# A change to a kernel

A Trainium2 kernel in raw Bass. Each change is traced through the code before it is run; then its result is given, and at the end why.

## The inputs

From the reference program:

~~~python
D_MODEL = 1024
BATCH = 1
SEQ = 512
DEPTH = 2
N_BRANCHES = 4
BRANCH_WIDTH = D_MODEL // 2
D_FF = 2816
ROPE_THETA = 10000.0
NORM_EPS = 1e-6
M2_HEAD_DIM = 64
M2_HEADS = BRANCH_WIDTH // M2_HEAD_DIM
M2_GROUPS = 2
M2_STATE = 64
M2_CONV = 4
M2_CHUNK = 128
M2_CONV_DIM = BRANCH_WIDTH + 2 * M2_GROUPS * M2_STATE
M2_IN = BRANCH_WIDTH + M2_CONV_DIM + M2_HEADS
S5_GROUP = 16
S5_GROUPS = BRANCH_WIDTH // S5_GROUP
S5_STATE = 64
S5_IN = BRANCH_WIDTH
DSA_HEAD_DIM = 64
DSA_HEADS = BRANCH_WIDTH // DSA_HEAD_DIM
DSA_IDX_HEADS = 4
DSA_IDX_DIM = 64
DSA_TOPK = 256
DSA_QBLOCK = 128
DSA_IN = 3 * BRANCH_WIDTH + DSA_IDX_HEADS * DSA_IDX_DIM + DSA_IDX_DIM + DSA_IDX_HEADS
HG_HEADS = 4
HG_KDIM = 128
HG_VDIM = BRANCH_WIDTH // HG_HEADS
HG_CHUNK = 32
HG_IN = 2 * HG_HEADS * HG_KDIM + 2 * BRANCH_WIDTH
D_IN = M2_IN + S5_IN + DSA_IN + HG_IN
IN_SPLITS = [M2_IN, M2_IN + S5_IN, M2_IN + S5_IN + DSA_IN]
kernel_name = "hybrid_gated_ssd_s5_dsa_hgrn2_macaron"
~~~

The reference program's inputs, by name, type and shape:

~~~text
x: float32 [1, 512, 1024]
positions: int32 [1, 512]
ffn1_norm: float32 [2, 1024]
ffn1_w1: float32 [2, 1024, 2816]
ffn1_w3: float32 [2, 1024, 2816]
ffn1_w2: float32 [2, 2816, 1024]
mix_norm: float32 [2, 1024]
w_in: float32 [2, 1024, 5708]
w_gate: float32 [2, 1024, 4096]
w_branch: float32 [2, 4, 512, 1024]
w_out: float32 [2, 1024, 1024]
m2_conv_w: float32 [2, 4, 768]
m2_conv_b: float32 [2, 768]
m2_dt_bias: float32 [2, 8]
m2_a_log: float32 [2, 8]
m2_d: float32 [2, 8]
m2_norm: float32 [2, 512]
s5_lam_re: float32 [2, 32, 64]
s5_lam_im: float32 [2, 32, 64]
s5_b_re: float32 [2, 32, 64, 16]
s5_b_im: float32 [2, 32, 64, 16]
s5_c_re: float32 [2, 32, 16, 64]
s5_c_im: float32 [2, 32, 16, 64]
s5_d: float32 [2, 512]
s5_log_dt: float32 [2, 32]
s5_w_glu: float32 [2, 512, 1024]
dsa_q_norm: float32 [2, 64]
dsa_k_norm: float32 [2, 64]
hg_gamma: float32 [2, 512]
hg_norm: float32 [2, 512]
ffn2_norm: float32 [2, 1024]
ffn2_w1: float32 [2, 1024, 2816]
ffn2_w3: float32 [2, 1024, 2816]
ffn2_w2: float32 [2, 2816, 1024]
~~~

## The kernel

This version passes the check below. Parts that the changes do not touch are left out, as marked.

~~~python
import math
import numpy as np
import concourse.bass as bass
from concourse import mybir
from contextlib import ExitStack
DEPTH, SEQ, DM, DFF = 2, 512, 1024, 2816
BW = DM // 2
P = 128
KT = DM // P
NB = SEQ // P
BT = BW // P
EPS = 1e-6
# ... lines 13 to 27 left out
FFN_LOTS = 2 * FF_TILES + KT * len(THIRDS)
ORDER = (1, 2, 0, 3)
TURN = {g: i for i, g in enumerate(ORDER)}
# ... lines 31 to 36 left out
def script():
    def lots(*kinds):
        return [("lot", k, i) for k, n in kinds for i in range(n)]
# ... lines 40 to 46 left out
        out, total, used = [], sum(step[0] != "merge" for step in fill), 0
        for i, step in enumerate(steps):
            upto = (i + 1) * total // len(steps)
            out += [step] + take(fill, upto - used)
            used = upto
        return out
    def merges(g, a=0, b=KT // 2):
        return [step for pair in range(a, b)
                for step in (("gate", g, 2 * pair), ("gate", g, 2 * pair + 1), ("branch", g, pair), ("merge", g, pair))]
    def topk(b, first, to):
# ... lines 57 to 64 stand in the diff
    s += [("glu", 3), ("glu_end", 2), ("glu_mul", 3)] + topk(1, 2, 4) + [("pair", "v", 2), ("m2_decay",), ("glu_end", 3)]
    fill = merges(1) + lots(("xbc", 6), ("z", 4))
    s += take(fill, 2) + [("att_start",), ("m2_dt",)] + topk(1, 4, 6) + take(fill, 2)
    picks = topk(1, 6, 8) + topk(2, 0, 8) + topk(3, 0, 8)
    late = []
    for u in range(PAIRS):
        some, picks = picks[:PICKS_BY_PAIR[u]], picks[PICKS_BY_PAIR[u]:]
        s += [("att", u)] + late + some + [("m2_conv", i) for i in CONVS_BY_PAIR.get(u, ())]
        step = take(fill, LOTS_BY_PAIR[u])
        late = [x for x in step if x[0] == "merge"]
# ... lines 75 to 82 left out
    s += [("lot", "hf", 2), ("m2_square",), ("lot", "hf", 3), ("hg_init",), ("hg_gates", 0, 0), ("lot", "hq", 0), ("m2_norm",), ("lot", "hq", 1)]
    s += [("hg_gates", 0, 1), ("m2_end",), ("lot", "hq", 2), ("lot", "hq", 3), ("hg_start",), ("hg_gates", 0, 2)]
    fill = [("lot", "hg", 0), ("pair", "hv", 2)] + [("lot", "hg", i) for i in (1, 2, 3)] + merges(0)
# ... lines 86 to 96 left out
def mix_lots():
    lots = []
    for step in SCRIPT:
        if step[0] == "lot":
# ... lines 101 to 105 left out
        elif step[0] in ("glu", "out"):
# ... lines 107 to 111 left out
MIX_LOTS = len(MIX)
NLOT = 2 * FFN_LOTS + MIX_LOTS
MIX0, FFN2_0 = FFN_LOTS, FFN_LOTS + MIX_LOTS
def outputs_of(kind):
    return 2 if kind == "glu" or kind.startswith("branch") else 1
# ... lines 117 to 121 left out
for _i, (_kind, _j) in enumerate(MIX):
    if _kind in ("v", "hv") and _j % 2 == 0:
        USED_AT[MIX0 + _i] += 1
        assert all((MIX0 + _i + _l * NLOT) % 4 != 3 for _l in range(DEPTH)), (_kind, _j, (MIX0 + _i) % 4)
LOT_AT = {MIX[_i]: MIX0 + _i for _i in range(MIX_LOTS)}
def out_at(kind, i, half=0):
    return OUT0[LOT_AT[(kind, i)]] + half
# ... lines 129 to 134 left out
CON_SIZES = dict(ident=128, upper=512, blk=128, hgmask=128, hgreset=512, tvec=64, cnz=64, eye16=16,
# ... lines 136 to 144 left out
X_AT, H_AT, RING_AT = 0, 8, 24
MERGED_AT, YHL_AT, ARENA_AT = 48, 56, 64
CON_OFF = 97 * TILE + 96
def trunk(nc, x_in, positions, w_lots, par_in, s5_in, con_in, gamma_in, out, s5_taps, s5_ud):
# ... lines 149 to 151 left out
    AFT = ACT
    ctx = ExitStack()
    with ctx:
# ... lines 155 to 158 left out
        h_hi = at("h_hi", [P, KT, SEQ], f32r, H_AT)
        h_lo = at("h_lo", [P, KT, SEQ], f32r, H_AT + 8)
# ... lines 161 to 185 left out
        ident, ones = C("ident"), C("upper", P, 2 * P)
# ... lines 187 to 234 left out
        da_v = at("da_v", [P, NB, BW], f32, A + 21)
# ... lines 236 to 241 left out
        m2_xdt = at("m2_xdt", [P, NB, BW], f32, A)
# ... lines 243 to 262 left out
        hv = at("hv", [P, NB, BW], f32, A + 12)
# ... lines 264 to 267 left out
        x_nat = at("x_nat", [P, NB, DM], f32, ARENA_AT)
# ... lines 269 to 272 left out
        o_nat = at("o_nat", [P, NB, DM], f32, ARENA_AT)
        banks = nc.alloc_psum_tensor("bank", [P, 8, SEQ], f32)
        bank = [banks[:, i] for i in range(8)]
        STREAM = """raw_in0 raw_in1 raw_in2 raw_in3 hi_done lo_done out_done free0 free1 free2 free3 par_in sq_done
            sq_used sq_sums rstd_ready h_hi_done h_done silu_done gated_done g_hi_done g_done""".split()
        MIXED = """normed_ready h_step mg_hi_done mg_done s5_in s5_step s5_args s5_powers s5_phase s5_rot
            s5_aj s5_ca_ready s5_mag_ready s5_gen s5_tap_psum s5_tap_done s5_tap_d s5_tap_out s5_w_psum s5_w_done
            s5_u_out s5_u_in s5_bu s5_bu_used s5_state s5_taps_in s5_y s5_y2_act s5_y2_dve s5_back s5_y_used m2_zs
            gel_hi_done gel_done glu_y_done y_hi_done y_done small_psum small_done merge_used da_sq da_ms
            da_ln da_rms da_shifted da_rope da_rot_done da_rel da_relu da_score da_logit da_max da_exp da_rec da_prob
# ... lines 283 to 286 left out
        ONCE = """act_seq dve_seq pool_seq mix_clear c_con c_ones c_rest c_freq c_x0 c_x1 c_x2 c_x3 c_pos c_gam p_x p_xt
            p_ang p_trig p_gam1 p_seq e_x e_o e_od e_out""".split()
        S = {}
# ... lines 290 to 297 left out
        OUT = Outputs()
        IN_SLOT = [[sum((n + l * NLOT) % 4 == s for l in range(layer) for n in range(NLOT)) for s in range(4)]
                   for layer in range(DEPTH)]
        def out_at(kind, i, half=0):
            return OUT[LOT_AT[(kind, i)]] + half
        def LOT(n):
            return OUT.layer * NLOT + n
# ... lines 305 to 313 left out
        def wait_out(eng, t):
            eng.wait_ge(S["out_done"], t + 1)
        def wait_taken(eng, t):
            t0, it = t if isinstance(t, tuple) else (t, 0)
            if isinstance(t, tuple) or t >= 0:
                eng.wait_ge(S["free%d" % (t0 % 4)], it + (t0 // 4 + 1))
        def split_hi(act, n0, it=0):
            if isinstance(it, int) and n0 >= NLOT and OUT.layer == DEPTH - 1:
                return
            s = slot(n0)
            if n0 >= 4:
                act.wait_ge(S["out_done"], USED_AT[n0 - 4] + 4 * it + OUT.layer * OUT0[NLOT])
            act.wait_ge(S["raw_in%d" % s], 16 * (it + (n0 // 4 + 1 + IN_SLOT[OUT.layer][s])))
            act.activation(w_hi[:, s], raw[:, s], AFT.Copy).then_inc(S["hi_done"], 1)
        def split_lo(eng, n0, it=0):
            if isinstance(it, int) and n0 >= NLOT and OUT.layer == DEPTH - 1:
                return
            s = slot(n0)
            eng.wait_ge(S["hi_done"], 4 * it + (n0 + 1 + OUT.layer * NLOT))
            eng.tensor_tensor(w_lo[:, s], raw[:, s], w_hi[:, s].bitcast(f32), SUB).then_inc(S["lo_done"], 1)
        GAIN = ("ffn1_norm", "mix_norm", "ffn2_norm", "ffn1_norm")
        H_RAW = (0, KT, 3 * KT, 4 * KT)
        def y_bank(f, e):
            return bank[4 + 2 * f + e][:, :].rearrange("p (j t o) -> p j t o", t=S5_Q, o=16)
        def y_columns(f, e):
            y = s5_y2[:, :, P * f:P * (f + 1)].rearrange("p t (j e o) -> p e j t o", e=2, o=16)
# ... lines 340 to 345 stand in the diff
            def __init__(self, eng, sem):
                self.eng, self.sem, self.n = eng, sem, 0
            def do(self, ins):
                self.n += 1
                ins.then_inc(self.sem, 1)
                return self.n
            def need(self, n):
                self.eng.wait_ge(self.sem, n)
        @block.tensor
        def _(pe):
            def gemm(n0, it, xh, xl, nk, k0=0, t0=None, ready=None):
                s, t0 = slot(n0), OUT[n0] if t0 is None else t0
                begin(n0, it, t0)
                for k in range(nk):
                    if ready is not None:
                        pe.wait_ge(S[ready[0]], ready[1] + k + 1)
                    m = passes(bank[t0 % 4], s, k0 + k, xh, xl, k, nk)
                m.then_inc(S["out_done"], 1)
            def begin(n0, it, t0):
                pe.wait_ge(S["lo_done"], it * 4 + (n0 + 1 + OUT.layer * NLOT))
                if t0 >= 4:
                    pe.wait_ge(S["free%d" % (t0 % 4)], it + t0 // 4)
# ... lines 368 to 371 left out
            def gemm_first(n0, xh, xl, ready, base):
                for n in (n0, n0 + 1):
                    begin(n, 0, OUT[n])
                for k in range(KT):
                    pe.wait_ge(S[ready], base + k + 1)
                    for n in (n0, n0 + 1):
                        m = passes(bank[OUT[n] % 4], slot(n), k, xh, xl, k, KT)
                        if k == KT - 1:
                            m.then_inc(S["out_done"], 1)
            def gemm_tokens(n0, cols, lots=1):
                s, w = slot(n0), P * lots
                pe.wait_ge(S["lo_done"], LOT(n0 + lots))
                per = NB // lots
                for b in range(NB):
                    t = OUT[n0] + b // per
                    if b % per == 0:
                        pe.wait_ge(S["free%d" % (t % 4)], t // 4)
# ... lines 389 to 391 left out
                    for k in range(KT):
                        pe.matmul(o, h_hi[:, k, tok], wh[:, :, k], start=(k == 0), stop=False)
                        pe.matmul(o, h_lo[:, k, tok], wh[:, :, k], start=False, stop=False)
                        m = pe.matmul(o, h_hi[:, k, tok], wl[:, :, k], start=False, stop=(k == KT - 1))
                    if b % per == per - 1:
                        m.then_inc(S["out_done"], 1)
# ... lines 398 to 402 left out
                    pe.wait_ge(S["s5_w_done"], len(S5_W_TURNS[0]))
                pe.matmul(bank[6][:, :], ones, sq_sum[:, :], start=True, stop=True).then_inc(S["sq_sums"], 1)
            def ffn(which, nb):
                n, g0 = nb, G(which)
                for th, J in enumerate(THIRDS):
                    if th == 0:
                        start = OUT.layer == which == 0
                        if start:
                            first_lots()
                        else:
# ... lines 413 to 426 stand in the diff
                    n, g0 = n + 2 * J, g0 + J
                    if OUT.layer == DEPTH - 1 and which == 1 and th == len(THIRDS) - 1:
                        for j in range(KT):
                            gemm(n + j, 0, g_hi, g_lo, J, ready=("g_done", g0 - J) if j == 0 else None)
                            if j:
                                out_turn(j - 1, OUT[n + j - 1])
                        out_turn(KT - 1, OUT[n + KT - 1])
                        return
                    with pe.Fori(0, 2) as it:
                        for j in range(4):
                            gemm(n + j, it, g_hi, g_lo, J, ready=("g_done", g0 - J) if j == 0 else None)
# ... lines 438 to 440 left out
            def x_turn(c):
                pe.wait_ge(S["c_x%d" % c], 16)
                for i in (2 * c, 2 * c + 1):
                    for b in range(NB):
                        m = pe.transpose(bank[i][:, P * b:P * (b + 1)], x_nat[:, b, P * i:P * (i + 1)], ident)
                    m.then_inc(S["p_x"], 1)
            def first_parts(n, k0, k1):
                for k in range(k0, k1):
                    pe.wait_ge(S["h_done"], k + 1)
                    m = passes(bank[n], n, k, h_hi, h_lo, k, KT)
                return m
            def first_lots():
# ... lines 453 to 460 stand in the diff
                for k in range(4, KT):
                    for n in range(2):
                        m = first_parts(n, k, k + 1)
                        if k == KT - 1:
                            m.then_inc(S["out_done"], 1)
            def out_turn(i, t):
                wait_taken(pe, t)
# ... lines 468 to 474 stand in the diff
                for st in range(S5_TILES):
                    q, jt = st % 4, st // 4
                    for c in range(2):
                        m = pe.matmul(bank[4][32 * q:32 * q + 32, P * jt:P * (jt + 1)], s5_bbp[:, c, st],
                                      s5_ca[:, c, st, 0:S5_Q], start=(c == 0), stop=(c == 1))
                m.then_inc(S["s5_tap_psum"], 1)
            def gemm_h(n, ready=None):
# ... lines 482 to 494 stand in the diff
                    if k < KT - 1:
                        m.then_inc(S["h_step"], 1)
                    if k == 1:
                        norm_sums(1)
            def lot(kind, i):
                n = LOT_AT[(kind, i)]
                gemm_h(n, ready=("h_done", H(2 * KT)) if n == MIX0 + 4 else None)
            def out(i):
                n = LOT_AT[("out", i)]
                if i == 0:
                    gemm_first(n, mg_hi, mg_lo, "mg_done", 0)
                elif i > 1:
                    gemm(n, 0, mg_hi, mg_lo, KT)
# ... lines 508 to 511 left out
            def glu(i):
                n = LOT_AT[("glu", i)]
                for half in range(2):
                    gemm(n, 0, gel_hi, gel_lo, BT, k0=4 * half, t0=OUT[n] + half,
                         ready=("gel_done", 0) if i == half == 0 else None)
            def turn_small():
                wait_taken(pe, out_at("ks", 0))
                pe.wait_ge(S["s5_w_done"], 8)
                for b in range(NB):
                    m = pe.transpose(bank[7][:, 16 * b:16 * b + 12], small_t[64:76, P * b:P * (b + 1)],
                                     C("ident")[64:76, 64:76])
# ... lines 523 to 525 left out
            def branch(g, pair):
# ... lines 527 to 531 left out
                for half in range(2):
                    gemm(n, 0, y_hi, y_lo, BT, k0=BT * half, t0=OUT[n] + half, ready=None if half else ready)
            def s5_w_(phase):
                if phase == 0:
                    pe.wait_ge(S["s5_gen"], 1)
                for j in S5_W_TURNS[phase]:
# ... lines 538 to 541 left out
                    for i in range(4):
                        m = pe.transpose(bank[S5_W_BANK[j]][:, P * i:P * (i + 1)], s5_pre[:, j // 4, 4 * (j % 4) + i],
                                         ident)
# ... lines 545 to 555 left out
            def s5_out(phase):
# ... lines 557 to 576 left out
            def s5_back():
                for f in range(2):
                    pe.wait_ge(S["s5_y2_act"], f + 1)
                    pe.wait_ge(S["s5_y2_dve"], f + 1)
                    for t in range(S5_Q):
                        for a in range(2):
                            r = slice(64 * a, 64 * a + 64)
                            m = pe.transpose(bank[4 + 2 * f + a][:, S5_CH * t:S5_CH * (t + 1)],
                                             s5_y2[r, t, P * f:P * (f + 1)], ident[r, r])
                    m.then_inc(S["s5_back"], 1)
            def s5_end():
# ... lines 588 to 594 left out
            def da_square(g):
                pass
            def da_rope(g, a, b):
# ... lines 598 to 606 left out
            def da_index(b):
                if b == 1:
                    pe.wait_ge(S["s5_y_used"], 4)
                    wait_taken(pe, out_at("ks", 0))
                    wait_taken(pe, out_at("qi", 1))
# ... lines 612 to 629 left out
            def turn(u, e):
# ... lines 631 to 641 left out
                for j in range(b + 1):
                    m = pe.transpose(turn_bank(u, e)[:, P * j:P * (j + 1)], da_p[:, v % 4, P * j:P * (j + 1)], ident)
# ... lines 644 to 679 left out
            def m2_acs(phase):
# ... lines 681 to 686 left out
                else:
                    pe.wait_ge(S["m2_acs_hi"], 3)
                    for b in range(NB):
                        m = pe.transpose(bank[5][:, 8 * b:8 * b + 8], acs_p[0:8, P * b:P * (b + 1)],
                                         C("ident")[0:8, 0:8])
                    m.then_inc(S["m2_acs_turn"], 1)
            def m2_prep(phase):
# ... lines 694 to 696 left out
                if phase in (1, 2):
                    for b in range(2 * phase - 2, 2 * phase):
                        if b >= 2:
                            pe.wait_ge(S["m2_xdt_done"], b - 1)
                        for i in range(4):
                            m = pe.transpose(bank[6 + b % 2][:, P * i:P * (i + 1)], m2_xc[i][:, P * b:P * (b + 1)],
                                             ident)
# ... lines 704 to 762 left out
            def hg_products(h):
# ... lines 764 to 772 left out
                for j in range(NB):
                    t = slice(P * j, P * (j + 1))
                    m = pe.transpose(bank[5][:, t], scr[:, 3, t], ident)
# ... lines 776 to 798 left out
            def hg_norm(h):
                pe.wait_ge(S["hg_o"], NB * (h + 1))
                for j in range(NB):
                    m = pe.transpose(bank[7][:, P * j:P * (j + 1)], he[:, h % 2, 1, P * j:P * (j + 1)], ident)
# ... lines 803 to 805 left out
            STEPS = dict(lot=lot, pair=pair, turn_small=turn_small, out=out, out_start=out_start, glu=glu, glu_mul=glu_mul, glu_end=glu_end,
                         gate=gate, branch=branch, merge=merge, da_square=da_square,
                         quad=quad, s5_w=s5_w_, s5_in=s5_in_, s5_out=s5_out, s5_back=s5_back,
                         s5_end=s5_end, da_norm=da_norm, da_rope=da_rope, da_index=da_index, da_topk=da_topk, att_start=att_start,
# ... lines 810 to 827 left out
        def _(sp):
            turns, upper, freq = P, CON_AT["blk"], CON_AT["invfreq"]
            def load_lot(layer, n):
                s = (layer * NLOT + n) % 4
                sp.dma_start(raw[:, s].rearrange("p k m -> p (k m)"), w_lots[layer * NLOT + n]) \
                  .then_inc(S["raw_in%d" % s], 16)
            def load_par(layer):
                sp.dma_start(par[:, :], par_in[layer]).then_inc(S["par_in"], 16)
            def load_x(c):
                cols = slice(2 * P * c, 2 * P * (c + 1))
                sp.dma_start(x_nat[:, :, cols], x_in.rearrange("(b p) m -> p b m", p=P)[:, :, cols]) \
                  .then_inc(S["c_x%d" % c], 16)
            sp.dma_start(con[:, 0:turns], con_in[:, 0:turns]).then_inc(S["c_con"], 16)
# ... lines 841 to 849 left out
            sp.dma_start(con[:, turns:upper], con_in[:, turns:upper]).then_inc(S["c_ones"], 16)
            sp.dma_start(pos_i[:, :], positions.partition_broadcast(P)).then_inc(S["c_pos"], 16)
            sp.dma_start(con[:, freq:NCON], con_in[:, freq:NCON]).then_inc(S["c_freq"], 16)
            sp.dma_start(gam[:, :, :], gamma_in).then_inc(S["c_gam"], 16)
            for layer in range(DEPTH):
                OUT.layer = layer
                def ring(first, to):
                    with sp.Fori(first, to) as it:
                        for n in range(4):
                            sp.wait_ge(S["lo_done"], it * 4 + LOT(n - 3))
                            sp.dma_start(raw[:, slot(n)].rearrange("p k m -> p (k m)"),
                                         w_lots[layer * NLOT + it * 4 + n]).then_inc(S["raw_in%d" % slot(n)], 16)
                def lot_after(n):
                    sp.wait_ge(S["lo_done"], LOT(n - 3))
                    load_lot(layer, n)
                def halves_across(g):
                    wait_taken(sp, out_at("qk"[g], 3))
                    for i in range(4):
                        to, of = slice(32 * i, 32 * i + 32), slice(32 * (i ^ 1), 32 * (i ^ 1) + 32)
                        sp.dma_start(da_s[to].rearrange("p j s -> p (j s)"),
                                     da_qk[of, 4 * g:4 * g + 4].rearrange("p j s -> p (j s)")).then_inc(S["da_shifted"], 16)
                if layer:
                    sp.wait_ge(S["lo_done"], LOT(4))
                    sp.wait_ge(S["mix_clear"], 1)
                ring(1, 3)
                if layer == 0:
                    sp.dma_start(con[:, upper:freq], con_in[:, upper:freq]).then_inc(S["c_rest"], 16)
                sp.dma_start(s5_bc[:, :, :, :].rearrange("p a b c -> p (a b c)"), s5_in[layer, :, 0:1024]) \
                  .then_inc(S["s5_in"], 16)
                sp.dma_start(s5_bp[:, :, :, :].rearrange("p a b c -> p (a b c)"), s5_in[layer, :, 1024:2048]) \
                  .then_inc(S["s5_in"], 16)
                ring(3, MIX0 // 4)
                sp.wait_ge(S["s5_tap_d"], 4)
                taps = s5_taps.rearrange("i (j g) c -> g i j c", g=8)
                for g in range(8):
                    sp.dma_start(taps[g], s5_tap[16 * g:16 * g + 16]).then_inc(S["s5_tap_out"], 16)
                ring(MIX0 // 4, MIX0 // 4 + 2)
                sp.wait_ge(S["s5_tap_out"], 16 * 8)
                sp.wait_ge(S["out_done"], OUT[MIX0])
                for i in range(S5_Q):
                    sp.dma_start(s5_t[16 * i:16 * i + 16], s5_taps[:, :, P - 16 * i:2 * P - 16 * i]) \
                      .then_inc(S["s5_taps_in"], 16)
                turn = FFN2_0 // 4 + 3
                for i in range(4):
                    wait_taken(sp, out_at("u", i))
                    sp.dma_start(s5_ud[P * i:P * (i + 1)], s5_uc[:, i]).then_inc(S["s5_u_out"], 16)
                next_lot = MIX0 // 4 * 4 + 8
                sp.wait_ge(S["s5_u_out"], 16 * 4)
                u_by_step = s5_ud.rearrange("(g i) t c -> t i g c", i=16)
                for t in range(S5_Q):
                    if t % 4 == 0:
                        lot_after(next_lot + t // 4)
# ... lines 902 to 912 stand in the diff
                for n in (2, 3):
                    lot_after(next_lot + n)
                ring(MIX0 // 4 + 6, turn)
                sp.wait_ge(S["h_done"], H(H_RAW[2] + KT))
                if layer < DEPTH - 1:
                    load_par(layer + 1)
                ring(turn, NLOT // 4)
                for n in range(NLOT // 4 * 4, NLOT):
                    lot_after(n)
                for n in range(NLOT, NLOT + 4 if layer < DEPTH - 1 else NLOT):
# ... lines 923 to 934 stand in the diff
                split_lo(pool, LOT_AT[(kind, i)] + 4)
            seq = Order(pool, S["pool_seq"])
            def s5_products(out, x0, y0, x1, y1, op):
                tmp = s5_tmp[:, 0:math.prod(out.shape[1:])]
                tmp = tmp.rearrange("p (a b c) -> p a b c", a=out.shape[1], b=out.shape[2]) if len(out.shape) == 4 \
                    else tmp.rearrange("p (a b) -> p a b", a=out.shape[1])
                seq.do(pool.tensor_tensor(out, x0, y0, MUL))
                seq.need(seq.do(pool.tensor_tensor(tmp, x1, y1, MUL)))
                seq.need(seq.do(pool.tensor_tensor(out, out, tmp, op)))
            def s5_matrices():
# ... lines 945 to 970 left out
            def mixing():
                pool.wait_ge(S["lo_done"], LOT(MIX0 + 4))
                for step in SCRIPT:
                    if step[0] == "lot":
# ... lines 975 to 978 left out
                    elif step[0] == "quad":
                        pool.wait_ge(S["lo_done"], LOT(LOT_AT[step[1:]] + 5))
                        for i in range(1, 4):
                            after(step[1], i)
                    elif step[0] in ("glu", "out"):
# ... lines 984 to 995 left out
        def _(act):
# ... lines 997 to 999 left out
            def tile_of(r, i, t):
# ... lines 1001 to 1003 left out
                act.activation(h_hi[:, i], x[:, i], AFT.Copy, scale=PC(GAIN[r], i)).then_inc(S["h_hi_done"], 1)
# ... lines 1005 to 1011 left out
            def rstd_of(r):
                act.wait_ge(S["sq_sums"], R(r + 1))
                chain(act.activation(rstd[:, :], bank[6][:, :], AFT.Ln, scale=1.0 / DM, bias=epsc[:, :]))
                act.activation(rstd[:, :], rstd[:, :], AFT.Exp, scale=-0.5).then_inc(S["rstd_ready"], 1)
            def ffn(which, nb):
# ... lines 1017 to 1021 left out
                for th, J in enumerate(THIRDS):
                    def up(it, ahead=False):
                        for q in range(2):
# ... lines 1025 to 1028 left out
                            act.wait_ge(S["free%d" % (ta % 4)], it + (ta // 4 + 1))
# ... lines 1030 to 1032 left out
                            act.activation(g_hi[:, it * 2 + q], gated[:, q], AFT.Copy).then_inc(S["g_hi_done"], 1)
                    first = start and th == 0
                    if first:
                        up(0, ahead=True)
                    with act.Fori(1 if first else 0, J // 2) as it:
                        up(it)
                    n, g0 = n + 2 * J, g0 + J
                    if which == 0:
                        s5_prepare(2 * th)
                        if OUT.layer == th == 0:
                            trig()
                    if th == len(THIRDS) - 1:
# ... lines 1045 to 1051 stand in the diff
                            tile_of(2 * which + 1, j, (OUT[n + j], 0))
                    else:
                        with act.Fori(0, 2) as it:
                            for j in range(4):
                                split_hi(act, n + j + 4, it)
# ... lines 1057 to 1070 stand in the diff
                act.activation(rope_cos[:, :], ang[:, 1], AFT.Sin, scale=-1.0, bias=half_pi[:, :]) \
                   .then_inc(S["p_trig"], 1)
                act.wait_ge(S["p_gam1"], 1)
                act.activation(gtmp[:, 1], gtmp[:, 0], AFT.Exp).then_inc(S["p_trig"], 1)
            def s5_prepare(phase):
                pw = lambda i: s5_pw[:, i].rearrange("p a b -> p (a b)")
                if phase == 0:
                    act.wait_ge(S["par_in"], 16 * (OUT.layer + 1))
                    act.activation(s5_k[:, 0], PR("log_dt"), AFT.Exp).then_inc(S["s5_step"], 1)
                elif phase == 1:
# ... lines 1081 to 1092 left out
                elif phase == 4:
                    act.wait_ge(S["s5_tap_psum"], 1)
                    act.wait_ge(S["s5_gen"], 1)
                    act.activation(s5_tap[:, :, P:2 * P], bank[4][:, :].rearrange("p (a b) -> p a b", b=P), AFT.Copy) \
                       .then_inc(S["s5_tap_done"], 1)
            def evac(dst, n, func=AFT.Copy, **kw):
# ... lines 1099 to 1101 left out
                act.activation(dst, src, func, **kw).then_inc(S["free%d" % (t % 4)], 1)
                split_hi(act, n + 4)
            def split_y(g, i, src, scale=1.0):
                if TURN[g]:
                    wait_out(act, out_at("branch%d" % ORDER[TURN[g] - 1], KT // 2 - 1, 1))
                act.activation(y_hi[:, i], src, AFT.Copy, scale=scale).then_inc(S["y_hi_done"], 1)
            def pair(kind, i):
                n, dst = LOT_AT[(kind, i)], da_v if kind == "v" else hv
                for half in range(2):
                    t = OUT[n] + half
                    wait_out(act, t)
                    src = bank[t % 4][:, :].rearrange("p (b m) -> p b m", b=2)
                    act.activation(dst[:, 2 * half:2 * half + 2, P * i:P * (i + 2)], src, AFT.Copy) \
                       .then_inc(S["free%d" % (t % 4)], 1)
                split_hi(act, n + 4)
                split_hi(act, n + 5)
            def lot(kind, i):
                n = LOT_AT[(kind, i)]
                if kind == "ks":
# ... lines 1121 to 1123 left out
                    act.activation(small_t[64:76, :], src[64:76, :], AFT.Copy)
                    act.activation(da_ki[0:64, :], src[0:64, :], AFT.Copy)
                    act.activation(da_ki[64:128, :], src[0:64, :], AFT.Copy).then_inc(S["free%d" % (t % 4)], 1)
# ... lines 1127 to 1129 left out
                elif kind == "qi":
# ... lines 1131 to 1150 left out
            def out_start(phase):
                for i in (range(KT - 2), range(KT - 2, KT))[phase]:
                    act.wait_ge(S["merge_used"], KT * (len(ORDER) - 1) + i + 1)
                    act.activation(mg_hi[:, i], merged[:, i], AFT.Copy).then_inc(S["mg_hi_done"], 1)
            def turn_small():
                act.wait_ge(S["small_psum"], 1)
                src = bank[7][:, 0:64].rearrange("p (b m) -> p b m", m=16)[:, :, 0:12]
                act.activation(small[:, :, :], src, AFT.Copy).then_inc(S["small_done"], 1)
            def gate(g, i):
                n = LOT_AT[("gate%d" % g, i)]
                t, done = OUT[n], KT * TURN[g] + i
                wait_out(act, t)
                if done >= 2:
                    act.wait_ge(S["merge_used"], done - 1)
                else:
                    act.wait_ge(S["da_rot_done"], 8)
                act.activation(gate_th[:, i % 2], bank[t % 4][:, :], AFT.Tanh, scale=0.5).then_inc(S["free%d" % (t % 4)], 1)
# ... lines 1168 to 1172 left out
            def quad(kind, i):
                n = LOT_AT[(kind, i)]
                rstd_of(1)
                for k in range(KT):
# ... lines 1177 to 1182 left out
                    act.activation(h_hi[:, k], normed[:, k % 2], AFT.Copy).then_inc(S["h_hi_done"], 1)
                for j in range(1, 4):
                    split_hi(act, n + 4 + j)
            def s5_w_(phase):
                for j in S5_W_TURNS[phase]:
                    act.wait_ge(S["s5_w_psum"], j + 1)
                    act.activation(s5_w[:, j // 4, 4 * (j % 4):4 * (j % 4) + 4].rearrange("p a b -> p (a b)"),
                                   bank[S5_W_BANK[j]][:, :], AFT.Copy).then_inc(S["s5_w_done"], 1)
            def s5_in_():
                pass
            def s5_out(phase):
                if phase:
                    for f in range(2):
                        act.wait_ge(S["s5_y"], f + 1)
                        act.activation(y_columns(f, 0), y_bank(f, 0), AFT.Copy).then_inc(S["s5_y2_act"], 1)
            def s5_back():
                pass
            def s5_end():
                for i in range(4):
                    f, a = i % 2, i // 2
                    act.wait_ge(S["s5_back"], f + 1)
# ... lines 1204 to 1209 left out
                    act.activation(gel_hi[:, i], gel[:, i % 2], AFT.Copy).then_inc(S["gel_hi_done"], 1)
            def glu(i):
                n = LOT_AT[("glu", i)]
# ... lines 1213 to 1216 left out
                act.activation(glu_th[:, i % 2], bank[t % 4][:, :], AFT.Tanh, scale=0.5).then_inc(S["free%d" % (t % 4)], 1)
# ... lines 1218 to 1223 left out
            def da_square(g):
# ... lines 1225 to 1229 left out
            def da_rope(g, a, b):
# ... lines 1231 to 1239 left out
            def da_index(b):
# ... lines 1241 to 1255 left out
            def scale(u):
                hp, b = UNITS[u]
                w = P * (b + 1)
                for v in (2 * u, 2 * u + 1):
                    act.wait_ge(S["da_rec"], v + 1)
                    act.activation(da_p[:, v % 4, 0:w], da_p[:, v % 4, 0:w], AFT.Copy, scale=da_st[:, v, 3:4]) \
                       .then_inc(S["da_prob"], 1)
            def copy(u, e):
# ... lines 1264 to 1268 left out
                act.activation(da_pt[:, e, 0:w], turn_bank(u, e)[:, 0:w], AFT.Copy).then_inc(S["da_pt_ready"], 1)
            def high_att(b, src=bank[7][:, :].rearrange("p (h t) -> p h t", t=P)):
                wait_out(act, out_at("branch%d" % ORDER[TURN[2] - 1], KT // 2 - 1, 1))
                act.activation(y_hi[:, :, P * b:P * (b + 1)], src, AFT.Copy).then_inc(S["y_hi_done"], 1)
# ... lines 1273 to 1276 left out
            def att(u):
# ... lines 1278 to 1282 left out
                if hp == 0 and b:
                    act.wait_ge(S["da_pv"], u)
                    if b == 1:
                        act.wait_ge(S["da_rot_done"], 8)
                        act.activation(da_o[:, :, :].rearrange("p h t -> p (h t)"), bank[7][:, :], AFT.Copy) \
# ... lines 1288 to 1314 left out
            def m2_acs(phase):
                if phase == 0:
                    act.wait_ge(S["m2_acs"], 1)
                    act.activation(acs_t[32:64, :], bank[4][32:64, :], AFT.Copy).then_inc(S["m2_acs_hi"], 1)
                    act.activation(acs_r[0:32, :], bank[4][0:32, :], AFT.Copy).then_inc(S["m2_acs_hi"], 1)
                    act.activation(acs_p[0:32, :], bank[4][0:32, :], AFT.Copy).then_inc(S["m2_acs_hi"], 1)
# ... lines 1321 to 1340 left out
            def m2_norm():
                act.wait_ge(S["m2_ms"], 1)
                chain(act.activation(m2_rs[:, :], bank[4][:, :], AFT.Ln, scale=1.0 / BW, bias=epsc[:, :]))
# ... lines 1344 to 1370 left out
            def hg_head(h, phase):
                if phase == 0:
                    act.wait_ge(S["hg_ket"], h + 1)
                    act.activation(hken[:, :, :].rearrange("p a b -> p (a b)"), bank[5][:, :], AFT.Copy) \
# ... lines 1375 to 1388 left out
            STEPS = dict(lot=lot, pair=pair, turn_small=turn_small, out=out, out_start=out_start, glu=glu, glu_mul=glu_mul, glu_end=glu_end,
                         gate=gate, branch=branch, merge=merge, da_square=da_square,
                         quad=quad, s5_w=s5_w_, s5_in=s5_in_, s5_out=s5_out, s5_back=s5_back,
                         s5_end=s5_end, da_norm=da_norm, da_rope=da_rope, da_index=da_index, da_topk=da_topk, att_start=att_start,
# ... lines 1393 to 1403 left out
            for layer in range(DEPTH):
# ... lines 1405 to 1407 left out
                else:
                    act.wait_ge(S["p_seq"], 1)
                    act.activation(warm, epsc, AFT.Copy)
                    act.wait_ge(S["par_in"], 16)
                    for i in range(KT):
                        act.wait_ge(S["p_x"], i + 1)
                        act.activation(h_hi[:, i], bank[i][:, :], AFT.Copy, scale=PC(GAIN[0], i)) \
                           .then_inc(S["h_hi_done"], 1)
                        act.activation(x[:, i], bank[i][:, :], AFT.Copy).then_inc(S["p_xt"], 1)
# ... lines 1417 to 1428 left out
        def _(dve):
# ... lines 1430 to 1443 left out
            def low(r, i):
                V.wait_ge(S["h_hi_done"], H(H_RAW[r] + i + 1))
                V.scalar_tensor_tensor(h_lo[:, i], x[:, i], PC(GAIN[r], i), h_hi[:, i].bitcast(f32), MUL, SUB) \
# ... lines 1447 to 1450 left out
            def normalise_h():
                V.wait_ge(S["rstd_ready"], R(2))
                def rest(i):
                    V.wait_ge(S["h_hi_done"], H(2 * KT + i + 1))
                    V.tensor_tensor(h_lo[:, i], normed[:, i % 2], h_hi[:, i].bitcast(f32), SUB) \
                     .then_inc(S["h_done"], 1)
                def keep_u(j):
# ... lines 1458 to 1460 left out
                    V.tensor_tensor(s5_uc[:, j], by_step(bank[t % 4][:, :]), by_step(rstd[:, :]), MUL) \
                     .then_inc(S["free%d" % (t % 4)], 1)
# ... lines 1463 to 1470 left out
                split_lo(V, MIX0 + 4)
# ... lines 1472 to 1474 left out
            def ffn(which, nb):
                n, g0 = nb, G(which)
                V.wait_ge(S["rstd_ready"], R(2 * which + 1))
                for th, J in enumerate(THIRDS):
                    with V.Fori(0, J // 2) as it:
                        for q in range(2):
                            na, nbb = n + 2 * q, n + 2 * q + 1
                            ta, tb = OUT[na], OUT[nbb]
                            V.wait_ge(S["out_done"], it * 4 + (ta + 1))
                            V.tensor_tensor(silu_a[:, q], bank[ta % 4][:, :], rstd[:, :], MUL).then_inc(S["free%d" % (ta % 4)], 1)
                            split_lo(V, na + 4, it)
                            V.wait_ge(S["out_done"], it * 4 + (tb + 1))
                            V.tensor_tensor(gated[:, q], bank[tb % 4][:, :], rstd[:, :], MUL).then_inc(S["free%d" % (tb % 4)], 1)
                            V.wait_ge(S["free%d" % (tb % 4)], it + (tb // 4 + 1))
# ... lines 1489 to 1499 left out
                    def down(j, it):
                        t = OUT[n + j]
                        V.wait_ge(S["out_done"], it * 4 + (t + 1))
                        i = it * 4 + j if not isinstance(it, int) else j
                        V.scalar_tensor_tensor(x[:, i], bank[t % 4][:, :], 0.5, x[:, i], MUL, ADD) \
                         .then_inc(S["free%d" % (t % 4)], 1)
                    if th == len(THIRDS) - 1:
                        final = which == 1 and OUT.layer == DEPTH - 1
                        for j in range(KT):
                            down(j, 0)
                            split_lo(V, n + j + 4, 0)
                            if not final:
# ... lines 1512 to 1520 stand in the diff
                                split_lo(V, n + j + 4, it)
                                down(j, it)
                        if which == 0:
                            s5_prepare(2 * th + 1)
                    n += KT
            TT, TS, STT = V.tensor_tensor, V.tensor_scalar, V.scalar_tensor_tensor
            def low_y(g, i, src, scale=None):
                V.wait_ge(S["y_hi_done"], BT * TURN[g] + i + 1)
                hi = y_hi[:, i].bitcast(f32)
                ins = TT(y_lo[:, i], src, hi, SUB) if scale is None else STT(y_lo[:, i], src, scale, hi, MUL, SUB)
                ins.then_inc(S["y_done"], 1)
            def lot(kind, i):
# ... lines 1533 to 1535 left out
            def out(i):
                t = out_at("out", i)
                wait_out(V, t)
                STT(x[:, i], bank[t % 4][:, :], 0.5, x[:, i], MUL, ADD).then_inc(S["free%d" % (t % 4)], 1)
# ... lines 1540 to 1551 left out
            def merge(g, pair):
                for e in range(2):
# ... lines 1554 to 1557 left out
                    to = gate_th[:, e] if TURN[g] else merged[:, i]
                    STT(to, gate_th[:, e], 1.0, bank[tp % 4][:, :], ADD, MUL).then_inc(S["free%d" % (tp % 4)], 1)
# ... lines 1560 to 1652 left out
            def s5_out(phase):
# ... lines 1654 to 1657 left out
            def s5_back():
                pass
            def s5_end():
# ... lines 1661 to 1663 left out
            def glu(i):
                pass
            def glu_mul(i):
                t = OUT[LOT_AT[("glu", i)]]
# ... lines 1668 to 1671 left out
                STT(glu_y[i % 2][:, :], glu_th[:, i % 2], 1.0, bank[t % 4][:, :], ADD, MUL).then_inc(S["free%d" % (t % 4)], 1)
# ... lines 1673 to 1676 left out
            def da_square(g):
                pass
            def da_rope(g, a, b):
                gain = ("q_norm", "k_norm")[g]
                V.wait_ge(S["da_shifted"], 16 * 4 * (g + 1))
                for j in range(a, b):
# ... lines 1683 to 1686 left out
                    TT(qk, qk, da_s[:, j], ADD).then_inc(S["da_rope"], 1)
            def da_norm(g):
                for j in range(4):
                    V.wait_ge(S["da_rms"], 4 * g + j + 1)
                    V.wait_ge(S["da_rope"], 4 * g + j + 1)
                    TT(da_qk[:, 4 * g + j], da_qk[:, 4 * g + j], da_t[g][:, j], MUL).then_inc(S["da_rot_done"], 1)
            def da_index(b):
# ... lines 1694 to 1759 left out
            def m2_dt_():
# ... lines 1761 to 1765 left out
                TT(acs_sel[0:64, :], C("ident")[0:64, 0:8], C("ident")[0:64, 32:40], ADD).then_inc(S["m2_sel"], 1)
# ... lines 1767 to 1909 left out
            STEPS = dict(lot=lot, pair=pair, turn_small=turn_small, out=out, out_start=out_start, glu=glu, glu_mul=glu_mul, glu_end=glu_end,
                         gate=gate, branch=branch, merge=merge, da_square=da_square,
                         quad=quad, s5_w=s5_w_, s5_in=s5_in_, s5_out=s5_out, s5_back=s5_back,
                         s5_end=s5_end, da_norm=da_norm, da_rope=da_rope, da_index=da_index, da_topk=da_topk, att_start=att_start,
# ... lines 1914 to 1963 left out
            for layer in range(DEPTH):
# ... lines 1965 to 1980 left out
                V.wait_ge(S["lo_done"], LOT(FFN2_0 + 4))
                ffn(1, FFN2_0)
def kernel(**inputs):
# ... lines 1984 to 2006 left out
    m2, s5, da = 0, 2 * BW + 256 + 8, 3 * BW + 256 + 8
    hg = da + 3 * BW + 256 + 64 + 4
    parts = dict(z=lots(w_in[:, :, 0:BW]), xbc=lots(w_in[:, :, BW:2 * BW + 256]), u=lots(w_in[:, :, s5:s5 + BW]),
                 q=lots(w_in[:, :, da:da + BW]), k=lots(w_in[:, :, da + BW:da + 2 * BW]),
                 v=lots(w_in[:, :, da + 2 * BW:da + 3 * BW]), qi=lots(w_in[:, :, da + 3 * BW:da + 3 * BW + 256]))
    ki = w_in[:, :, da + 3 * BW + 256:da + 3 * BW + 320]
    parts["ks"] = lots(_np.concatenate([ki, w_in[:, :, hg - 4:hg], w_in[:, :, s5 - 8:s5]], 2))
    for i, name in enumerate(("hq", "hf", "hv", "hg")):
        parts[name] = lots(w_in[:, :, hg + BW * i:hg + BW * (i + 1)])
    for g in range(4):
        parts["gate%d" % g] = lots(a["w_gate"][:, :, DM * g:DM * (g + 1)])
# ... lines 2018 to 2020 left out
    parts["glu"] = _np.concatenate([w[:, 0:4], w[:, 4:8]], 3)
# ... lines 2022 to 2053 left out
    put("ident", _np.eye(P))
# ... lines 2055 to 2066 left out
    arrays = dict(x=a["x"].reshape(SEQ, DM), positions=a["positions"].reshape(SEQ), w_lots=w_lots, par=par,
# ... lines 2068 to 2073 left out
    args.append(nc.dram_tensor("out_x", (SEQ, DM), _mybir.dt.float32, kind="ExternalOutput").ap())
    args.append(nc.dram_tensor("s5_taps", (16, 32, 2 * P), _mybir.dt.float32, kind="Internal").ap())
    args.append(nc.dram_tensor("s5_ud", (BW, S5_Q, S5_CH), _mybir.dt.float32, kind="Internal").ap())
    trunk(nc, *args)
    r = _run(nc, [feed], core_ids=[0])
    return r.results[0]["out_x"].reshape(1, SEQ, DM)
~~~

## The check

Each version is built for the chip and then run in the instruction-level simulator with its race detector on. The run must end, and the outputs must be finite and agree with the reference within bounds. A version can fail by a data race, a semaphore race, a deadlock, NaN or inf, wrong values, a read of memory that it has not written, or a refusal by the build. The simulator fills memory that was never written with NaN and refuses most reads of bytes that still belong to an earlier tile. The race detector takes semaphore waits and drains, with what follows from them, as order. Queue order serves between TensorE's matmuls and transposes, except in the row-tile case below; on another engine it does not order a compute instruction's write after an earlier compute instruction's read, whatever the distance. It also counts as data races, when nothing orders them, two engines on one PSUM bank and 32-partition quadrant, reads included; two matmuls from different row tiles of one tiling mode into one bank and quadrant; and two Pool instructions in which different Q7 cores both read or both write the same 16 partitions, the cores being counted from each operand's start partition. A wait on an engine's compute instruction covers its earlier compute instructions. Most reads of SBUF or PSUM bytes last written under another tensor's name are refused, padding included.

## Change 1, to the kernel above

~~~diff
--- before.py
+++ after.py
@@ -57,8 +57,8 @@
         return [("da_topk", b, phase) for phase in range(first, to)]
     s = [("s5_w", 0), ("quad", "u", 0), ("s5_w", 1)] + lots(("ks", 1)) + [("lot", "q", 0), ("turn_small",)]
     s += [("lot", "q", 1), ("lot", "q", 2), ("s5_in",), ("lot", "q", 3), ("lot", "k", 0), ("s5_out", 0)]
-    s += [("lot", "k", 1), ("lot", "k", 2), ("s5_out", 1), ("da_square", 0), ("da_rope", 0, 0, 1), ("lot", "qi", 0), ("s5_back",)]
-    s += [("s5_end",), ("lot", "qi", 1), ("da_rope", 0, 1, 4), ("lot", "k", 3), ("da_index", 1), ("da_square", 1), ("glu", 0)]
+    s += [("lot", "k", 1), ("lot", "k", 2), ("s5_out", 1), ("da_square", 0), ("da_rope", 0, 0, 2), ("lot", "qi", 0), ("s5_back",)]
+    s += [("s5_end",), ("lot", "qi", 1), ("da_rope", 0, 2, 4), ("lot", "k", 3), ("da_index", 1), ("da_square", 1), ("glu", 0)]
     s += [("da_index", 2), ("glu_mul", 0), ("da_rope", 1, 0, 4), ("glu", 1), ("da_index", 3)]
     s += [("glu_end", 0), ("glu_mul", 1)]
     s += [("pair", "v", 0), ("glu_end", 1)] + topk(1, 0, 2) + [("da_norm", 0), ("glu", 2), ("glu_mul", 2), ("da_norm", 1)]
@@ -340,6 +340,8 @@
             return y[:, e]
         def turn_bank(u, e):
             return bank[5 if e and u >= PAIRS - 2 else 6]
+        def last_bank(t, half):
+            return bank[(t - 2 - half) % 4]
         def logit_bank(u, e):
             return bank[(6 if u == 1 else 4) + e]
         class Order:
@@ -413,14 +415,14 @@
                             gemm(n, 0, h_hi, h_lo, KT, ready=("h_done", H(H_RAW[2 * which])))
                             norm_sums(2 * which)
                             gemm(n + 1, 0, h_hi, h_lo, KT)
-                        gemm(n + 2, 0, h_hi, h_lo, KT)
                         if start:
-                            begin(3, 0, 3)
-                            first_parts(3, 0, 2)
+                            begin(2, 0, 2)
+                            first_parts(2, 0, 5)
                             norm_sums(0)
-                            first_parts(3, 2, KT).then_inc(S["out_done"], 1)
+                            first_parts(2, 5, KT).then_inc(S["out_done"], 1)
                         else:
-                            gemm(n + 3, 0, h_hi, h_lo, KT)
+                            gemm(n + 2, 0, h_hi, h_lo, KT)
+                        gemm(n + 3, 0, h_hi, h_lo, KT)
                     with pe.Fori(1 if th == 0 else 0, J // 2) as it:
                         for j in range(4):
                             gemm(n + j, it, h_hi, h_lo, KT)
@@ -453,8 +455,9 @@
                 x_turn(0)
                 x_turn(1)
                 begin(0, 0, 0)
-                first_parts(0, 0, 4)
+                first_parts(0, 0, 2)
                 x_turn(2)
+                first_parts(0, 2, 4)
                 x_turn(3)
                 begin(1, 0, 1)
                 first_parts(1, 0, 4)
@@ -468,7 +471,9 @@
                 if i in (4, 6):
                     pe.wait_ge(S["e_o"], NB * (i // 2 - 1))
                 for b in range(NB):
-                    m = pe.transpose(bank[4 + b][:, P * (i % 4):P * (i % 4 + 1)], x[:, i, P * b:P * (b + 1)], ident)
+                    to = last_bank(t, b // 2)[:, P * (b % 2):P * (b % 2 + 1)] if i == KT - 1 else \
+                        bank[4 + b][:, P * (i % 4):P * (i % 4 + 1)]
+                    m = pe.transpose(to, x[:, i, P * b:P * (b + 1)], ident)
                 m.then_inc(S["e_x"], 1)
             def s5_taps_of():
                 pe.wait_ge(S["s5_ca_ready"], 1)
@@ -482,13 +487,11 @@
                 gemm(n, 0, h_hi, h_lo, KT, ready=ready)
             def quad(kind, i):
                 n0 = LOT_AT[(kind, i)]
-                pe.wait_ge(S["lo_done"], LOT(n0 + 4))
-                for j in range(4):
-                    t = OUT[n0] + j
-                    pe.wait_ge(S["free%d" % (t % 4)], t // 4)
                 for k in range(KT):
                     pe.wait_ge(S["h_done"], H(H_RAW[1] + k + 1))
                     for j in range(4):
+                        if k == 0:
+                            begin(n0 + j, 0, OUT[n0] + j)
                         m = passes(bank[(OUT[n0] + j) % 4], slot(n0 + j), k, h_hi, h_lo, k, KT)
                         if k == KT - 1:
                             m.then_inc(S["out_done"], 1)
@@ -902,11 +905,13 @@
                     sp.dma_start(s5_u[16 * t:16 * t + 16], u_by_step[t]).then_inc(S["s5_u_in"], 16)
                 for n in (2, 3):
                     lot_after(next_lot + n)
-                ring(MIX0 // 4 + 3, MIX0 // 4 + 5)
+                ring(MIX0 // 4 + 3, MIX0 // 4 + 4)
+                next_lot = MIX0 // 4 * 4 + 20
+                for n in (-4, -3, -2):
+                    lot_after(next_lot + n)
                 sp.wait_ge(S["s5_y"], 2)
                 halves_across(0)
-                next_lot = MIX0 // 4 * 4 + 20
-                for n in (0, 1):
+                for n in (-1, 0, 1):
                     lot_after(next_lot + n)
                 sp.wait_ge(S["da_rope"], 4)
                 halves_across(1)
@@ -923,12 +928,12 @@
                     sp.wait_ge(S["lo_done"], LOT(n - 3))
                     load_lot(layer + 1, n - NLOT)
             outs = out.rearrange("(b p) m -> p b m", p=P)
-            for done, a, b in ((NB, 0, BW), (2 * NB, BW, DM - 2 * P), (2 * NB + 2, DM - 2 * P, DM)):
+            for done, a, b in ((NB, 0, BW), (2 * NB, BW, DM - 2 * P), (3 * NB, DM - 2 * P, DM - P), (3 * NB + 1, DM - P, DM)):
                 sp.wait_ge(S["e_o"], done)
                 if b == DM:
-                    sp.wait_ge(S["e_od"], 2)
+                    sp.wait_ge(S["e_od"], 1)
                 sp.dma_start(outs[:, :, a:b], o_nat[:, :, a:b]).then_inc(S["e_out"], 16)
-            sp.wait_ge(S["e_out"], 48)
+            sp.wait_ge(S["e_out"], 64)
         @block.gpsimd
         def _(pool):
             def after(kind, i):
@@ -1045,7 +1050,7 @@
                         if which == 1 and OUT.layer == DEPTH - 1:
                             for j in range(4):
                                 split_hi(act, n + j + 4)
-                            out_parts()
+                            out_parts(OUT[n + KT - 1])
                             return
                         for j in range(KT):
                             split_hi(act, n + j + 4)
@@ -1057,14 +1062,15 @@
                         if which == 0:
                             s5_prepare(2 * th + 1)
                     n += KT
-            def out_parts():
-                for done, a, b in ((4, 0, BW), (6, BW, DM - 2 * P)):
+            def out_parts(t):
+                for done, a, b in ((4, 0, BW), (6, BW, DM - 2 * P), (7, DM - 2 * P, DM - P)):
                     act.wait_ge(S["e_x"], done)
                     for k in range(NB):
-                        act.activation(o_nat[:, k, a:b], bank[4 + k][:, 0:b - a], AFT.Copy).then_inc(S["e_o"], 1)
+                        act.activation(o_nat[:, k, a:b], bank[4 + k][:, a % BW:a % BW + b - a], AFT.Copy) \
+                           .then_inc(S["e_o"], 1)
                 act.wait_ge(S["e_x"], KT)
-                for k in (0, 1):
-                    act.activation(o_nat[:, k, DM - 2 * P:DM], bank[4 + k][:, 2 * P:4 * P], AFT.Copy).then_inc(S["e_o"], 1)
+                act.activation(o_nat[:, 0:2, DM - P:DM], last_bank(t, 0)[:, 0:2 * P].rearrange("p (k m) -> p k m", k=2),
+                               AFT.Copy).then_inc(S["e_o"], 1)
             def trig():
                 act.wait_ge(S["p_ang"], 2)
                 act.activation(rope_sin[:, :], ang[:, 0], AFT.Sin, scale=C("sign", 0, 1)).then_inc(S["p_trig"], 1)
@@ -1512,9 +1518,8 @@
                                 tile_of(2 * which + 1, j)
                         if final:
                             V.wait_ge(S["e_x"], KT)
-                            for k in (2, 3):
-                                V.tensor_copy(o_nat[:, k, DM - 2 * P:DM], bank[4 + k][:, 2 * P:4 * P]) \
-                                 .then_inc(S["e_od"], 1)
+                            V.tensor_copy(o_nat[:, 2:4, DM - P:DM], last_bank(OUT[n + KT - 1], 1)[:, 0:2 * P]
+                                          .rearrange("p (k m) -> p k m", k=2)).then_inc(S["e_od"], 1)
                     else:
                         with V.Fori(0, 2) as it:
                             for j in range(4):
~~~

### Trace

**Step 1. Hunks in order.**
- Script: `("da_rope", 0, 0, 1)` and `(0, 1, 4)` become `(0, 0, 2)` and `(0, 2, 4)`.
- New helper `last_bank(t, half)`, naming a bank among 0..3.
- First FFN on PE: the lot split around `norm_sums(0)` is lot 2 (k 0..4, 5..7). Lot 3 becomes a plain `gemm`.
- `first_lots`: `x_turn(2)` moves between k=1 and k=2 of lot 0.
- `out_turn`: tile 7 goes to `last_bank`.
- `quad`: the collected waits become `begin` calls at k=0.
- SP mixing ring: the lot at offset 19 moves behind `halves_across(0)`.
- SP tail: four output DMAs, with waits on `e_o`, `e_od` and `e_out`.
- ACT `out_parts(t)` and the DVE tail: new ranges and banks for the last 128 columns.

**Step 2. Rope split.** On DVE the body is `for j in range(a, b)` after `V.wait_ge(S["da_shifted"], 16 * 4 * (g + 1))`. Ranges 0..1 and 2..3 still give four `da_rope` increments, in order, so SP's `wait_ge(S["da_rope"], 4)` keeps its meaning. Could j=1 come before its data? One `halves_across(0)` delivers all of `da_s`, and j=0 already stood here waiting for 64. `da_qk[:, 1]` is in the source read by that DMA, and the full count orders the in-place write after the read. The PE and ACT bodies of `da_rope` are left out. Might they place the mean square of j=1 in a bank 4..7 that `s5_back` then overwrites? The printed `s5_back` waits only for `s5_y2_act` and `s5_y2_dve`, both signalled before the rope step. That stays open for lack of the lines.

**Step 3. `first_lots`.** `x_turn(c)` writes banks 2c and 2c+1, so `x_turn(2)` touches banks 4 and 5 while lot 0 accumulates in bank 0. The Trainium skill's PSUM page keeps accumulate bits per bank and quadrant, so the open group in bank 0 survives. `first_parts(0, 0, 2)` needs `h_done` 1 and 2, which come from x tiles 0 and 1, turned already. `first_parts(0, 2, 4)` needs 3 and 4, from `x_turn(1)`. The old order made PE wait for 4 before `x_turn(2)`, so the new one demands less. No cycle is added.

**Step 4. First FFN.** `begin(2, 0, 2)` waits `lo_done` >= 3; t0=2 needs no free wait. Is bank 2 drained of its x transpose? `first_lots` ends having seen `h_done` 8, and ACT copied `bank[2]` before signalling tile 2's `p_xt`. DVE's `low` forms `h_lo` from x. Parts 0..4 and 5..7 give k=0..7, with one `out_done` increment at the end. `gemm(n + 3)` with n=0 waits `lo_done` >= 4, writes bank 3 and increments `out_done` as the fourth. In the other branch lots 2 and 3 both remain.

`norm_sums(0)` writes bank 6 earlier, before lot 2's `out_done`. Bank 6's transpose was consumed by `h_done` >= 7. Could the squares need `out_done` 3? The producer is left out, but every other FFN entry calls `norm_sums` after only one lot. Nothing printed makes it depend on lot 2.

**Step 5. `quad`.** FFN_LOTS is 44 + 24 = 68, so n0=68. The removed waits are `lo_done` >= LOT(72) and four `free` waits with t//4. The `begin` calls wait `lo_done` >= 69, 70, 71, 72 plus layer*NLOT and the same `free` values, each before the first matmul into its bank. Can a count of 69 be met by another lot's increment? Lots 68..71 are split by DVE's `split_lo(V, n + j + 4, 0)` for j=4..7, and Pool starts mixing splits only after `LOT(MIX0 + 4)`. One engine signals in order, so each count means its own lot. The `h_done` wait now precedes them. DVE's `down`, `split_lo`, `tile_of` chain needs nothing from PE that PE has not already issued, so neither order blocks.

**Step 6. SP ring.** MIX0//4 = 17. The old ring, it=20..21, loads 80..87. The new one loads 80..83, then next_lot=88 gives 84, 85, 86, then the halves, then 87, 88, 89. Every lot is loaded once, in lot order (in layer 0 slots 0,1,2,3,0,1). Does delaying 87 starve something needed for `s5_y` 2? Mixing indices run u 0..3, ks 4, q 5..8, k0..k2 9..11, qi 12 and 13, k3 14, glu 15 and 16, v 17 and 18, glu2 19. `s5_out(1)` follows index 11, lot 79. Load 86 waits for the split of index 14, which follows k1's evacuation, before `s5_out(1)`. Load 87 is glu2, used far later. Load 89 waits for the split of index 17, which follows qi1. That is before the k half is required. No cycle. `halves_across(0)` retains both its waits.

**Step 7. Last turn on PE.** Let t = OUT[n+7]. The targets are banks (t-2)%4 and (t-3)%4, which held outputs 5 and 4. `wait_taken(pe, t)` waits for DVE's `down(7)`, and a wait on an instruction covers the earlier `down(5)` and `down(4)`. That also orders the read of `x[:, 7]`. Columns are 128*(b%2), with b//2 choosing the bank. Tile 6 waits `e_o` >= 8, so ACT has finished the second range before banks 4..7 are rewritten. Tile 7 leaves those banks alone while ACT reads them.

**Step 8. ACT and DVE tail.** Range (7, 768, 896) reads columns 768 % 512 = 256 to 384, where tile 6 lies (i%4=2). Ranges 0..512 and 512..768 read 0..512 and 0..256. After `e_x` 8, ACT reads bank (t-2)%4 and DVE reads bank (t-3)%4. The banks differ, so no collision. Views are [128, 2, 128] fp32 on both sides, PSUM to SBUF, legal for both engines. ACT's `n` has passed `n + 2 * J`, and DVE indexes `down` from the same n, so both t agree with PE's.

**Step 9. Output DMAs.** `e_o` runs 4, 8, 12, 13; SP waits for exactly those, and for `e_od` 1 last. Four DMAs give `e_out` 64. Columns 0..511, 512..767, 768..895 and 896..1023 cover the output once, each after its writes. In columns 896..1023, rows 0..1 come from ACT and 2..3 from DVE.

**Step 10. Weighing.** No printed line yields a fault. The riskiest new access is tile 7's transpose into ring banks just used by the down projection; `wait_taken(pe, t)` closes it. What remains is the unseen PE and ACT body of `da_rope` for j=1 beside `s5_back`, a possible bank race that cannot be asserted. The forecast is a pass.

Verdict before the run: it passes the check (chance of passing: 75 in 100).

### Result

The version passed the check.

## Why change 1 passed

A near version failed with a data race:

~~~text
PsumBankConflict: PSUM bank conflict (core 0): PE WRITE(bank) and the earlier Activation READ(bank) both use PSUM bank 4, partitions 0-31, and nothing orders them: the earlier instruction is Activation instruction #1518 and engine PE is only synchronized with Activation instructions through #1517.
Prior Instruction I-16560 : ACT Activation wait:S[e_x]>=7 out=[dt.float32@o_nat_162_set+768:[[4096, 128], [1, 128]]] in=[dt.float32@bank_set+2304:[[4096, 128], [1, 128]], 0, 1, 0] func=ActivationFunctionType.Copy  update:S[e_o]++1
[cut]
~~~

From that version to this one (the hunks that bear on the fault; one other is left out):

~~~diff
--- before.py
+++ after.py
@@ -341,4 +341,6 @@
         def turn_bank(u, e):
             return bank[5 if e and u >= PAIRS - 2 else 6]
+        def last_bank(t, half):
+            return bank[(t - 2 - half) % 4]
         def logit_bank(u, e):
             return bank[(6 if u == 1 else 4) + e]
@@ -470,5 +472,7 @@
                     pe.wait_ge(S["e_o"], NB * (i // 2 - 1))
                 for b in range(NB):
-                    m = pe.transpose(bank[4 + b][:, P * (i % 4):P * (i % 4 + 1)], x[:, i, P * b:P * (b + 1)], ident)
+                    to = last_bank(t, b // 2)[:, P * (b % 2):P * (b % 2 + 1)] if i == KT - 1 else \
+                        bank[4 + b][:, P * (i % 4):P * (i % 4 + 1)]
+                    m = pe.transpose(to, x[:, i, P * b:P * (b + 1)], ident)
                 m.then_inc(S["e_x"], 1)
             def s5_taps_of():
@@ -1047,5 +1051,5 @@
                             for j in range(4):
                                 split_hi(act, n + j + 4)
-                            out_parts()
+                            out_parts(OUT[n + KT - 1])
                             return
                         for j in range(KT):
@@ -1059,5 +1063,5 @@
                             s5_prepare(2 * th + 1)
                     n += KT
-            def out_parts():
+            def out_parts(t):
                 for done, a, b in ((4, 0, BW), (6, BW, DM - 2 * P), (7, DM - 2 * P, DM - P)):
                     act.wait_ge(S["e_x"], done)
@@ -1066,6 +1070,6 @@
                            .then_inc(S["e_o"], 1)
                 act.wait_ge(S["e_x"], KT)
-                for k in (0, 1):
-                    act.activation(o_nat[:, k, DM - P:DM], bank[4 + k][:, 3 * P:4 * P], AFT.Copy).then_inc(S["e_o"], 1)
+                act.activation(o_nat[:, 0:2, DM - P:DM], last_bank(t, 0)[:, 0:2 * P].rearrange("p (k m) -> p k m", k=2),
+                               AFT.Copy).then_inc(S["e_o"], 1)
             def trig():
                 act.wait_ge(S["p_ang"], 2)
@@ -1515,7 +1519,6 @@
                         if final:
                             V.wait_ge(S["e_x"], KT)
-                            for k in (2, 3):
-                                V.tensor_copy(o_nat[:, k, DM - P:DM], bank[4 + k][:, 3 * P:4 * P]) \
-                                 .then_inc(S["e_od"], 1)
+                            V.tensor_copy(o_nat[:, 2:4, DM - P:DM], last_bank(OUT[n + KT - 1], 1)[:, 0:2 * P]
+                                          .rearrange("p (k m) -> p k m", k=2)).then_inc(S["e_od"], 1)
                     else:
                         with V.Fori(0, 2) as it:
~~~

The weakest place is the third read range. After `e_x` reaches 7, ACT reads banks 4 to 7, columns 256 to 383, while PE goes on to tile 7, whose `out_turn` has no `e_o` wait (only `i in (4, 6)` has one).

In the near version tile 7 also went to `bank[4 + b]`, columns 384 to 511. The message shows the ACT read at `bank_set+2304`, which is 4 × 512 + 256 (bank 4, column 256), under `wait:S[e_x]>=7`. Nothing orders it before the PE write. Disjoint columns do not help. By the check's rule and the Trainium skill's PSUM page, two engines on one bank and quadrant need an order.

Here tile 7 goes to `last_bank(t, b // 2)`, banks (t-2)%4 and (t-3)%4, always among 0 to 3. Those held down outputs 5 and 4, and `wait_taken(pe, t)` waits for DVE's read of output 7, which covers its earlier reads.

After `e_x` 8, ACT reads `last_bank(t, 0)` and DVE reads `last_bank(OUT[n + KT - 1], 1)`, two different banks. ACT gets the same `t` through `out_parts(OUT[n + KT - 1])`.

On a chip. No chip run of this version is shown, and a pass in the simulator leaves that open.

The trace in hindsight. The forecast was right. Step 7 decided it: tile 7 leaves banks 4 to 7 while ACT reads them, and `wait_taken(pe, t)` frees the two ring banks. Step 8 adds that ACT and DVE then read different banks. The near run confirms the danger that step 7 describes as avoided.

The pass settles, for the simulator, the doubts of steps 2 and 10 about the left-out `da_rope` bodies beside `s5_back`, and that of step 4 about the left-out producer of the squares. Those parts rested on unseen lines.

To carry over. When a PSUM read is split so that it starts one transpose earlier, check whether the next PE write enters the same bank and quadrant, even at other columns. If it moves to reused banks, check that a wait covers their last readers and that the two new readers use different banks.
